# A change to a kernel

A Trainium2 kernel in raw Bass. Each change is traced through the code before it is run; then its result is given, and at the end why.

## The inputs

From the reference program:

~~~python
D_MODEL = 1024
BATCH = 1
SEQ = 256
DEPTH = 1
HQ_A = 8
HKV_A = 2
DH_A = 64
WINDOW = 128
BLOCK_A = 128
H_B = 4
DK_B = 128
DV_B = 256
GK_RANK = 16
GATE_NORMALIZER = 16.0
CHUNK_B = 64
SUB_B = 16
D_FF = 2816
CONV_W = 3
EPS = 1e-6
QA_W = HQ_A * DH_A
KVA_W = HKV_A * DH_A
QKB_W = H_B * DK_B
VB_W = H_B * DV_B
SPLITS = (QA_W, KVA_W, KVA_W, QKB_W, QKB_W, VB_W, VB_W, GK_RANK, D_MODEL, D_MODEL)
IN_W = QA_W + 2 * KVA_W + 2 * QKB_W + 2 * VB_W + GK_RANK + 2 * D_MODEL
DEPTH_2 = 2
N_EVEN = (DEPTH_2 + 1) // 2
N_ODD = DEPTH_2 // 2
POOL_WINDOWS = (2, 4, 8, 16)
POOL_GROUPS = len(POOL_WINDOWS)
POOL_GROUP_DIM = D_MODEL // POOL_GROUPS
SSM_EXPAND = 2
SSM_D_INNER = SSM_EXPAND * D_MODEL
SSM_HEAD_DIM = 64
SSM_N_HEADS = SSM_D_INNER // SSM_HEAD_DIM
SSM_N_GROUPS = 8
SSM_HEADS_PER_GROUP = SSM_N_HEADS // SSM_N_GROUPS
SSM_D_STATE = 128
SSM_CONV = 4
SSM_CHUNK = 128
SSM_BC_DIM = SSM_N_GROUPS * SSM_D_STATE
SSM_CONV_DIM = SSM_D_INNER + 2 * SSM_BC_DIM
N_EXPERTS = 8
def setup_inputs(seed=0):
    out = dict(first_inputs(seed))
    for name, value in second_inputs(seed + 1).items():
        if name != "x":
            out[name + "_2"] = value
    return out
def setup_inputs(seed=0):
    import zlib
    import numpy as np
    out = dict(_drawn_inputs(seed))
    spreads = {}
    factors = {'q_norm_g': 2.897, 'k_norm_g': 3.176, 'sinks': 9.761, 'conv_b': 2.866}
    for name, (base, spread) in spreads.items():
        noise = np.random.default_rng([zlib.crc32(name.encode()), seed]).standard_normal(out[name].shape)
        drawn = base * np.exp(spread * noise) if base else spread * noise
        out[name] = jnp.asarray(drawn.astype(out[name].dtype))
    for name, factor in factors.items():
        out[name] = (out[name] * factor).astype(out[name].dtype)
    return out
~~~

## The kernel

This version passes the check below. Parts that the changes do not touch are left out, as marked.

~~~python
import concourse.bass as bass
from concourse import mybir
from contextlib import ExitStack
F32 = mybir.dt.float32
F32R = mybir.dt.float32r
BF16 = mybir.dt.bfloat16
I32 = mybir.dt.int32
ALU = mybir.AluOpType
ACT = mybir.ActivationFunctionType
AX = mybir.AxisListType
P = 128
S = 256
T = S // P
D = 1024
DC = D // P
EPS, SSM_EPS = 1e-6, 1e-5
QA, KVA, QKB, VB, GKR = 512, 128, 512, 1024, 16
# ... lines 18 to 20 left out
C_KA, C_VA, C_QB = QA, QA + KVA, QA + 2 * KVA
# ... lines 22 to 24 left out
C_GA = C_GK + GKR
# ... lines 26 to 30 left out
DI, BC, NH, NG, HPG, HD = 2048, 1024, 32, 8, 4, 64
# ... lines 32 to 36 left out
UC = 2048
RAW, SPL = 6, 3
WB = 512
def schedule():
    first, at = {}, 0
# ... lines 42 to 46 left out
UNIT = schedule()
# ... lines 48 to 50 left out
TURN = {}
_at = 0
for _name, _n in TURNS:
    TURN[_name] = _at
# ... lines 55 to 60 left out
def block_kernel(nc, I, out, stop="all"):
    ctx = ExitStack()
    with ctx:
        def sb(name, shape, dt=F32):
            return ctx.enter_context(nc.sbuf_tensor(name, shape, dt))
        def sem(name):
            return ctx.enter_context(nc.semaphore(name))
# ... lines 68 to 83 left out
        w_hi = sb("w_hi", [P, SPL, UC], F32R)
        w_lo = sb("w_lo", [P, SPL, UC], F32R)
        a0_hi = sb("a0_hi", [P, DC, S], F32R)
        a0_lo = sb("a0_lo", [P, DC, S], F32R)
        a1_hi = sb("a1_hi", [P, DC, S], F32R)
        a1_lo = sb("a1_lo", [P, DC, S], F32R)
        x = sb("x_res", [P, T, D])
        arena = sb("arena", [P, 15496])
        vec = sb("vec", [P, 3 * P])
# ... lines 93 to 95 left out
        stat = sb("stat", [P, 64])
# ... lines 97 to 100 left out
        ident, upper, lower, ones = (cst[:, k * P:(k + 1) * P] for k in range(4))
# ... lines 102 to 105 left out
        ss, sd, rstd = stat[:, 0:2], stat[:, 2:4], stat[:, 4:6]
# ... lines 107 to 116 left out
        V_MIX, V_FFN, V_CB, V_CW, V_BGK, V_G2, V_QG, V_KG, VA_N = 0, 8, 16, 38, 104, 108, 110, 111, 112
        V_POOL, V_DENSE, V_SSD, V_MOE, V_GN, V_SCB = (P + n for n in (0, 8, 16, 24, 32, 48))
        VB_N = 80
        V_SCW = 2 * P
        TMP = 11808
# ... lines 122 to 125 left out
        ps = [ctx.enter_context(nc.psum_tensor(f"ps{b}", [P, 512], F32)) for b in range(8)]
        raw_full = [sem(f"raw_full{k}") for k in range(RAW)]
        hi_done, lo_done, unit_used = sem("hi_done"), sem("lo_done"), sem("unit_used")
        s_x, s_vrow, s_rowv, s_small = sem("s_x"), sem("s_vrow"), sem("s_rowv"), sem("s_small")
        s_const, s_out = sem("s_const"), sem("s_out")
        s_vecT, s_vec = sem("s_vecT"), sem("s_vec")
# ... lines 132 to 137 stand in the diff
                self.eng, self.sem, self.n, self.base, self.per = eng, sem(name), 0, rounds, per
            def link(self, ins):
                self.n += 1
                ins.then_inc(self.sem, 1)
                self.eng.wait_ge(self.sem, self.base * self.per + self.n)
# ... lines 143 to 150 left out
        def used(u, rounds=0):
            return RAW * rounds + u + 1
        def load(sp, u, src, rounds=0, part=None):
# ... lines 154 to 159 left out
        def split_hi(act, u, rounds=0):
# ... lines 161 to 163 left out
            if u >= SPL:
                act.wait_ge(unit_used, RAW * rounds + u - SPL + 1)
            nc.scalar.activation(w_hi[:, u % SPL, :], raw[:, u % RAW, :], ACT.Copy).then_inc(hi_done, 1)
        def split_lo(dve, u, rounds=0):
# ... lines 168 to 170 left out
            nc.vector.tensor_tensor(w_lo[:, u % SPL, :], raw[:, u % RAW, :], w_hi[:, u % SPL, :].bitcast(F32),
                                    ALU.subtract).then_inc(lo_done, 1)
        def mm3(o, lh, ll, rh, rl, start, stop):
            nc.tensor.matmul(o, lh, rh, start=start, stop=False, skip_group_check=True)
            nc.tensor.matmul(o, lh, rl, start=False, stop=False, skip_group_check=True)
# ... lines 176 to 187 stand in the diff
                                   w_hi[:, slot, cols], w_lo[:, slot, cols], kc == 0, kc == DC - 1)
# ... lines 189 to 200 stand in the diff
                                   kc == 0 and f % 2 == 0, kc == DC - 1)
                last.then_inc(unit_used, 1)
        def mm_down(pe, u, src_hi, src_lo, banks, first, last_one, rounds=0, tiles=T, nk=2):
            pe.wait_ge(lo_done, RAW * rounds + u + 1)
            slot = u % SPL
            for k in range(nk):
                for t in range(tiles):
                    lh, ll = src_hi[:, k, t * P:(t + 1) * P], src_lo[:, k, t * P:(t + 1) * P]
                    for half in range(2):
                        cols = slice(k * D + half * 512, k * D + (half + 1) * 512)
# ... lines 211 to 271 stand in the diff
            return at
        def chunks_two(b0, b1):
            def at(c, n):
                buf, c = (b0, c) if c < DC else (b1, c - DC)
                return buf[:, c, :] if n == 1 else buf[:, c:c + n, :]
            return at
# ... lines 278 to 280 left out
        AT_BANKS = ((4,), (5,), (6, 7), (4, 5))
# ... lines 282 to 286 left out
        ya = z[:, :, 0:QA]
# ... lines 288 to 301 left out
        g_o = region(TMP, T, D)
        merged = z[:, :, C_QB:C_QB + D]
        f_acc, f_sg, f_p = region(0, 4, S), region(1024, 4, S), region(2048, 4, S)
        p_band, p_inv, p_tmp, p_scale = region(3072, 4, 3 * P), region(4608, 4, P), region(5120, 4 * WB), region(8192, D)
        cv = region(0, XBCC, S)
        zs = region(0, T, DI)
        xs = region(8192, T, DI)
# ... lines 309 to 323 left out
        m_hT = region(0, DC, S)
# ... lines 325 to 349 left out
        r_T, r_h, r_lg, r_m, r_e, r_g, r_rank, r_tab, r_diag, r_bc = (
            sem("r_" + k) for k in ("T", "h", "lg", "m", "e", "g", "rank", "tab", "diag", "bc"))
# ... lines 352 to 358 left out
            def link(ins):
                n[0] += 1
                ins.then_inc(s_const, 1)
                pool.wait_ge(s_const, n[0])
# ... lines 363 to 573 left out
        def _(act):
# ... lines 575 to 600 left out
            norm_act(act, "mix", C)
            act.wait_ge(s_vecT, 1)
            nc.scalar.activation(vec[:, 0:VA_N], ps[7][:, 0:VA_N], ACT.Copy)
# ... lines 604 to 610 stand in the diff
            def in_block(b, rounds, cols, n=WB):
                for u in (u0 + 2 * b + 2, u0 + 2 * b + 3):
                    split_hi(act, u, rounds)
                act.wait_ge(unit_used, used(u0 + 2 * b + 1, rounds))
                nc.scalar.activation(z[:, 0, cols], ps[2 * (b % 3)][:, 0:n], ACT.Copy).then_inc(z_act, 1)
# ... lines 616 to 618 left out
            def at_copy_turned():
                act.wait_ge(at_T, 1)
                for c in range(5):
                    g = V_QG if c < 4 else V_KG
                    last = nc.scalar.activation(at_qkT[:, c, :], ps[4 + c // 2][:, (c % 2) * S:(c % 2 + 1) * S], ACT.Copy,
                                                scale=vec[:, g:g + 1])
# ... lines 625 to 639 left out
            for v in range(12, 24):
# ... lines 641 to 660 left out
                if v % 2:
                    b = v // 2
                    n = min(WB, IN_W - b * WB)
                    act.wait_ge(unit_used, used(u0 + v))
# ... lines 665 to 671 stand in the diff
                nc.scalar.activation(g_k[:, t, :, :], ps[2 + t][:, :].rearrange("p (h i) -> p h i", h=HB), ACT.Copy)
            nc.scalar.activation(g_lrT[0:GKR, :, :], ps[4][0:GKR, 0:S].rearrange("p (t i) -> p t i", t=T),
                                 ACT.Copy).then_inc(gl_c, 1)
# ... lines 675 to 677 left out
            nc.scalar.activation(g_qe, g_qe, ACT.Ln, bias=1.0).then_inc(gl_l, 1)
            nc.scalar.activation(z[:, :, C_GA:C_GA + 2 * D], z[:, :, C_GA:C_GA + 2 * D], ACT.Sigmoid).then_inc(br_g, 1)
            for n in range(T * LEVELS):
                act.wait_ge(gl_d, n + 1)
                nc.scalar.activation(g_f[n % 4], g_f[n % 4], ACT.Exp, scale=1.0 / GATE_NORM).then_inc(gl_e, 1)
# ... lines 683 to 687 left out
            nc.scalar.activation(g_kdT, ps[4][:, :].rearrange("p (h i) -> p h i", h=HB), ACT.Copy).then_inc(gl_kc, 1)
# ... lines 689 to 694 left out
            for t in range(T):
                for hh in range(HB):
                    last = nc.scalar.activation(junk[:, hh * DVB:(hh + 1) * DVB],
                                                ps[4 + 2 * t + hh // 2][:, (hh % 2) * DVB:(hh % 2 + 1) * DVB],
# ... lines 699 to 714 stand in the diff
                                                    ACT.Identity, scale=taps[:, 2, fc:fc + 1],
                                                    bias=taps[:, 4, fc:fc + 1])
                        if fc % 2 == 1:
                            last.then_inc(f_tap, 1)
                def step(us, rounds, gate_unit, i, nf=4, dst=0, hi=True):
                    split_hi(act, us[0], rounds)
                    split_hi(act, us[1], rounds)
                    act.wait_ge(unit_used, used(gate_unit, rounds))
# ... lines 723 to 738 left out
                    nc.scalar.activation(a1_hi[:, dst:dst + nf, :], f_p[:, 0:nf, :], ACT.Copy).then_inc(f_hi, 1)
# ... lines 740 to 745 left out
            if level >= 1:
# ... lines 747 to 760 stand in the diff
                act.wait_ge(sd_y, 1)
                C.link(nc.scalar.activation(lg2, lgt, ACT.Abs))
                C.link(nc.scalar.activation(lg2, lg2, ACT.Exp, scale=-1.0))
                nc.scalar.activation(lg2, lg2, ACT.Ln, bias=1.0).then_inc(sd_l, 1)
                split_hi(act, X0 + 2)
                def conv_block(b, rounds, blk, chunk):
                    split_hi(act, X0 + 2 * b + 3, rounds)
                    act.wait_ge(unit_used, used(X0 + 2 * b + 1, rounds))
                    act.wait_ge(c_vec, blk + 1)
                    for fc in range(4):
                        last = nc.scalar.activation(c_acc[:, fc, :], ps[2 * (b % 3) + fc // 2][:, (fc % 2) * S:(fc % 2 + 1) * S],
                                                    ACT.Identity, scale=taps[:, 3, fc:fc + 1],
                                                    bias=taps[:, 4, fc:fc + 1])
# ... lines 774 to 797 left out
                for k in range(2 * NG):
# ... lines 799 to 802 left out
                    for r in range(HPG):
                        hd = t * NH + HPG * g + r
                        last = nc.scalar.activation(s_ex[k % 2][:, r, :], ps[k % 2][:, r * P:(r + 1) * P], ACT.Relu,
                                                    scale=-1.0, bias=acs[:, hd:hd + 1])
                    C.link(last)
                    nc.scalar.activation(s_ex[k % 2], s_ex[k % 2], ACT.Exp, scale=-1.0).then_inc(st_ex, 1)
                    if k % 2 == 0:
                        act.wait_ge(st_s, k // 2 + 1)
                        nc.scalar.activation(s_st, ps[6][:, 0:256].rearrange("p (r e) -> p r e", r=HPG),
                                             ACT.Copy).then_inc(st_sc, 1)
# ... lines 813 to 831 stand in the diff
                for k in range(2):
                    last = nc.scalar.activation(m_bc[:, 2 * k:2 * k + 2, :],
                                                ps[2 + k][:, :].rearrange("p (a s) -> p a s", a=2), ACT.Copy)
# ... lines 835 to 850 left out
                with act.Fori(0, n_tasks) as i:
# ... lines 852 to 872 left out
                    act.wait_ge(unit_used, RAW * n + (M0 + 6))
# ... lines 874 to 876 left out
                act.wait_ge(x_new, 4 * n_tasks + UPD["ssd"])
                norm_act(act, "final", C)
        @block.vector
        def _(dve):
# ... lines 881 to 887 stand in the diff
            def in_block(b, rounds, cols, n=WB):
                for u in (u0 + 2 * b + 2, u0 + 2 * b + 3):
                    split_lo(dve, u, rounds)
                dve.wait_ge(unit_used, used(u0 + 2 * b + 1, rounds))
                nc.vector.tensor_copy(z[:, 1, cols], ps[2 * (b % 3) + 1][:, 0:n]).then_inc(z_dve, 1)
# ... lines 893 to 937 left out
            for v in range(12, 24):
# ... lines 939 to 954 left out
                if v % 2:
                    b = v // 2
# ... lines 957 to 963 stand in the diff
                                               .rearrange("p (t i) -> p t i", t=T),
                                               vec[:, V_BGK + hh:V_BGK + hh + 1], None, ALU.add))
# ... lines 966 to 998 left out
            for t in range(T):
                for k in range(2):
                    last = (nc.vector.tensor_tensor(
                        g_o[:, t, k * 512:(k + 1) * 512].rearrange("p (h e) -> p h e", h=2),
                        ps[4 + 2 * t + k][:, :].rearrange("p (h e) -> p h e", h=2),
                        bcast(stat[:, 28 + 4 * t + 2 * k:30 + 4 * t + 2 * k], 2, DVB), ALU.mult))
# ... lines 1005 to 1011 stand in the diff
            dve.wait_ge(br_g, 1)
            dve.wait_ge(unit_used, used(u0 + 1))
            for t in range(T):
                for half in range(2):
                    cols = slice(C_GA + half * 512, C_GA + (half + 1) * 512)
# ... lines 1017 to 1021 left out
            dve.wait_ge(unit_used, used(UNIT["wb"] + 3))
            for t in range(T):
                for half in range(2):
                    at = slice(half * 512, (half + 1) * 512)
                    gb = z[:, t, C_GB + half * 512:C_GB + (half + 1) * 512]
# ... lines 1027 to 1047 stand in the diff
                        for w in range(CONV_W):
                            nc.vector.tensor_copy(taps[:, w, 0:nf], vec[:, bass.ds(i * 4 + (V_CW + w * FFC), nf)])
                        nc.vector.tensor_copy(taps[:, 4, 0:nf], vec[:, bass.ds(i * 4 + V_CB, nf)]).then_inc(f_vec, 1)
# ... lines 1051 to 1072 left out
                    dve.wait_ge(unit_used, used(up_unit, rounds))
# ... lines 1074 to 1078 left out
                    nc.vector.tensor_tensor(a1_lo[:, dst:dst + nf, :], f_p[:, 0:nf, :],
                                            a1_hi[:, dst:dst + nf, :].bitcast(F32), ALU.subtract).then_inc(f_lo, 1)
                step([u0 + 2, u0 + 3, u0 + 4, u0 + 5], 0, u0 + 3, 0)
                with dve.Fori(0, 4) as i:
                    step([u0 + 6 + k for k in range(6)], i, u0 + 9, i + 1)
# ... lines 1084 to 1090 stand in the diff
                dve.wait_ge(s_const, N_CONST)
                dve.wait_ge(pl_band, 4)
# ... lines 1093 to 1095 left out
                C.link(nc.vector.reciprocal(p_inv, p_inv))
                C.link(nc.vector.tensor_tensor(p_band[:, :, 0:P], p_band[:, :, 0:P], p_inv, ALU.mult))
# ... lines 1098 to 1108 stand in the diff
                        C.link(nc.vector.tensor_tensor(o, ps[4 + 2 * t + half][:, :], p_scale[:, at], ALU.mult))
                        nc.vector.tensor_tensor(x[:, t, at], x[:, t, at], o, ALU.add).then_inc(x_new, 1)
            if level >= 3:
                ffn(1)
# ... lines 1113 to 1119 stand in the diff
                                        ps[6][:, 0:T * NH].rearrange("p (t h) -> p t h", t=T),
                                        bcast(dt_bias, 1, T), ALU.add).then_inc(sd_y, 1)
# ... lines 1122 to 1127 left out
                def block_taps(blk):
                    for w in range(SCONV):
                        nc.vector.tensor_copy(taps[:, w, 0:4], vec[:, bass.ds(blk * 4 + (V_SCW + w * XBCC), 4)])
                    nc.vector.tensor_copy(taps[:, 4, 0:4], vec[:, bass.ds(blk * 4 + V_SCB, 4)]).then_inc(c_vec, 1)
# ... lines 1132 to 1190 left out
                        accumulate(k - 1)
                accumulate(2 * NG - 1)
# ... lines 1193 to 1207 stand in the diff
                R = [m_rt[:, k, :] for k in range(20)]
# ... lines 1209 to 1297 left out
                with dve.Fori(0, n_tasks) as i:
# ... lines 1299 to 1317 left out
                    for t in range(T):
                        for half in range(2):
                            at = slice(half * 512, (half + 1) * 512)
# ... lines 1321 to 1329 left out
        def _(pe):
            pe.wait_ge(s_const, N_CONST)
            pe.wait_ge(s_vrow, 16 * 17)
# ... lines 1333 to 1340 stand in the diff
            for b in range(3, 6):
                pe.wait_ge(z_act, b - 2)
                pe.wait_ge(z_dve, b - 2)
                mm_rows(pe, u0 + 2 * b, ps[2 * (b - 3):2 * (b - 3) + 2])
            def at_turn():
# ... lines 1346 to 1348 left out
                for c in range(5):
                    for t in range(T):
                        at = (c % 2) * S + t * P
                        last = nc.tensor.transpose(ps[4 + c // 2][:, at:at + P], at_qn[:, t, c * P:(c + 1) * P], ident)
                last.then_inc(at_T, 1)
            def at_scores(step):
# ... lines 1355 to 1360 left out
                for c in range(4):
                    bank, at = AT_BANKS[step][c * w // 512], c * w % 512
# ... lines 1363 to 1411 left out
                    at_values(3)
            pe.wait_ge(at_y, 2)
# ... lines 1414 to 1420 stand in the diff
                        nc.tensor.transpose(ps[2 * kk + t][:, hh * P:(hh + 1) * P],
                                            z[:, t, C_QB + kk * QKB + hh * P:C_QB + kk * QKB + (hh + 1) * P], ident)
# ... lines 1423 to 1455 left out
            for t in range(T):
                for hh in range(HB):
                    o = ps[4 + 2 * t + hh // 2][:, (hh % 2) * DVB:(hh % 2 + 1) * DVB]
                    last = nc.tensor.matmul(o, g_acc[:, t, hh, :], z[:, t, C_VB + hh * DVB:C_VB + (hh + 1) * DVB],
                                            start=True, stop=(t == 0))
                    if t:
# ... lines 1462 to 1484 stand in the diff
                        pe.wait_ge(f_lo, 6 * f + i + 1)
                    mm_down(pe, u, a1_hi[:, 0:2], a1_lo[:, 0:2], ps[4:8], first is True, False, rounds)
# ... lines 1487 to 1501 left out
                pe.wait_ge(f_mult, 6 * f + 5)
# ... lines 1503 to 1525 stand in the diff
                            c = 2 * g + k
                            cols = slice(c * 256, (c + 1) * 256)
# ... lines 1528 to 1541 stand in the diff
                        cols = slice(kc * NH, (kc + 1) * NH)
                        last = mm3(ps[6][:, t * NH:(t + 1) * NH], a0_hi[:, kc, t * P:(t + 1) * P],
                                   a0_lo[:, kc, t * P:(t + 1) * P], w_hi[:, D0 % SPL, cols], w_lo[:, D0 % SPL, cols],
                                   kc == 0, kc == DC - 1)
                last.then_inc(unit_used, 1)
# ... lines 1547 to 1607 left out
                for k in range(2 * NG):
                    tile_output(k)
# ... lines 1610 to 1631 stand in the diff
                                                start=(c == 0), stop=(c == DC - 1))
# ... lines 1633 to 1655 left out
                def project(u, bank, rounds):
                    for half in range(2):
                        pe.wait_ge(lo_done, RAW * rounds + (M0 + u + half + 1))
                        slot = (M0 + u + half) % SPL
                        for k in range(4):
                            kc = 4 * half + k
                            cols = slice(k * WB, (k + 1) * WB)
# ... lines 1663 to 1727 left out
~~~

## The check

Each version is built for the chip and then run in the instruction-level simulator with its race detector on. The run must end, and the outputs must be finite and agree with the reference within bounds. A version can fail by a data race, a semaphore race, a deadlock, NaN or inf, wrong values, a read of memory that it has not written, or a refusal by the build. The simulator fills memory that was never written with NaN and refuses most reads of bytes that still belong to an earlier tile.

## Change 1, to the kernel above

~~~diff
--- before.py
+++ after.py
@@ -132,6 +132,7 @@
         x_new, sq_sum, h_ready = sem("x_new"), sem("sq_sum"), sem("h_ready")
         turned, turn_hi, turn_lo = sem("turned"), sem("turn_hi"), sem("turn_lo")
         z_act, z_dve = sem("z_act"), sem("z_dve")
+        tile_done = sem("tile_done")
         N_CONST = 10 + 4 * 7
         class Chain:
             def __init__(self, eng, name, rounds=0, per=0):
@@ -176,12 +177,12 @@
             return nc.tensor.matmul(o, ll, rh, start=False, stop=stop, skip_group_check=True)
         def mm_rows(pe, u, banks, rounds=0, n=WB, halves=(0, 1), turn=None):
             for half in halves:
-                if turn:
-                    pe.wait_ge(turn_lo, TURN[turn] + 2 * half + 2)
                 pe.wait_ge(lo_done, RAW * rounds + u + half + 1)
                 slot = (u + half) % SPL
                 for k in range(4):
                     kc = 4 * half + k
+                    if turn:
+                        pe.wait_ge(turn_lo, 2 * TURN[turn] + kc + 1)
                     for t in range(T):
                         cols = slice(k * n, (k + 1) * n)
                         last = mm3(banks[t][:, 0:n], a0_hi[:, kc, t * P:(t + 1) * P], a0_lo[:, kc, t * P:(t + 1) * P],
@@ -189,12 +190,12 @@
                 last.then_inc(unit_used, 1)
         def mm_cols(pe, u, outs, rounds=0, n=WB, turn=None):
             for half in range(2):
-                if turn:
-                    pe.wait_ge(turn_lo, TURN[turn] + 2 * half + 2)
                 pe.wait_ge(lo_done, RAW * rounds + u + half + 1)
                 slot = (u + half) % SPL
                 for k in range(4):
                     kc = 4 * half + k
+                    if turn:
+                        pe.wait_ge(turn_lo, 2 * TURN[turn] + kc + 1)
                     for f in range(n // P):
                         cols = slice(k * n + f * P, k * n + (f + 1) * P)
                         last = mm3(outs[f], w_hi[:, slot, cols], w_lo[:, slot, cols], a0_hi[:, kc, :], a0_lo[:, kc, :],
@@ -211,61 +212,90 @@
                         mm = mm3(banks[2 * t + half][:, :], lh, ll, w_hi[:, slot, cols], w_lo[:, slot, cols],
                                  first and k == 0, last_one and k == nk - 1)
             mm.then_inc(unit_used, 1)
-        def norm_stat(act, width, eps):
-            nc.scalar.activation(sd, ss, ACT.Sqrt, scale=1.0 / width, bias=eps).then_inc(sq_sum, 1)
+        def mm_down_last(pe, u, src_hi, src_lo, banks, nk=2):
+            pe.wait_ge(lo_done, u + 1)
+            slot = u % SPL
+            for t in range(T):
+                for k in range(nk):
+                    lh, ll = src_hi[:, k, t * P:(t + 1) * P], src_lo[:, k, t * P:(t + 1) * P]
+                    for half in range(2):
+                        cols = slice(k * D + half * 512, k * D + (half + 1) * 512)
+                        mm = mm3(banks[2 * t + half][:, :], lh, ll, w_hi[:, slot, cols], w_lo[:, slot, cols],
+                                 False, k == nk - 1)
+                mm.then_inc(unit_used if t else tile_done, 1)
+        def sqrt_table(act):
+            nc.scalar.activation(stat[:, 6:7], ident[:, 0:1], ACT.Sqrt)
         NORMS = ["mix", "ffn0", "pool", "ffn1", "ssd", "moe", "final"]
         def norm_act(act, name, chain):
             n = NORMS.index(name)
             if name == "mix":
                 act.wait_ge(s_x, 16)
+            else:
+                sqrt_table(act)
             for t in range(T):
                 if name not in ("mix", "final"):
                     act.wait_ge(x_new, 4 * n - 2 + 2 * t)
                 chain.link(nc.scalar.activation(junk, x[:, t, :], ACT.Square, accum_out=ss[:, t:t + 1]))
-            norm_stat(act, D, EPS)
+                nc.scalar.activation(sd[:, t:t + 1], ss[:, t:t + 1], ACT.Sqrt, scale=1.0 / D, bias=EPS).then_inc(sq_sum, 1)
         def norm_dve(dve, name, chain):
             n = NORMS.index(name)
-            dve.wait_ge(sq_sum, n + 1 + (1 if name in ("moe", "final") else 0))
-            chain.link(nc.vector.reciprocal(rstd, sd))
-            if name == "final":
-                return
-            nc.vector.tensor_scalar(h[:, 0, :], x[:, 0, :], rstd[:, 0:1], None, ALU.mult)
-            nc.vector.tensor_scalar(h[:, 1, :], x[:, 1, :], rstd[:, 1:2], None, ALU.mult).then_inc(h_ready, 1)
+            for t in range(T):
+                dve.wait_ge(sq_sum, T * (n + (1 if name in ("moe", "final") else 0)) + t + 1)
+                chain.link(nc.vector.reciprocal(rstd[:, t:t + 1], sd[:, t:t + 1]))
+                if name != "final":
+                    nc.vector.tensor_scalar(h[:, t, :], x[:, t, :], rstd[:, t:t + 1], None, ALU.mult).then_inc(h_ready, 1)
+        def turn_at(c):
+            at = (c // 4 % 2) * S
+            return ps[c % 4][:, at:at + S]
+        def turn_norm_pe(pe, name, done):
+            for t in range(T):
+                pe.wait_ge(h_ready, T * NORMS.index(name) + t + 1)
+                for b in range(4):
+                    for c in (b, b + 4):
+                        last = nc.tensor.transpose(turn_at(c)[:, t * P:(t + 1) * P], h[:, t, c * P:(c + 1) * P], ident)
+                    if t == T - 1:
+                        last.then_inc(done, 1)
+        def turn_gain_pe(pe, name, src, chunks):
+            for q in range(chunks // 8):
+                for b in range(4):
+                    if q:
+                        pe.wait_ge(turn_lo, 2 * TURN[name] + 8 * (q - 1) + b + 5)
+                    for c in (8 * q + b, 8 * q + b + 4):
+                        for t in range(T):
+                            last = nc.tensor.transpose(turn_at(c)[:, t * P:(t + 1) * P], src[:, t, c * P:(c + 1) * P],
+                                                       ident)
+                    last.then_inc(turned, 1)
         def turn_pe(pe, name, src, chunks):
             for b in range(chunks // 2):
-                g = TURN[name] + b
-                if b >= 4:
-                    pe.wait_ge(turn_lo, g - 3)
                 for c in (2 * b, 2 * b + 1):
                     for t in range(T):
                         at = (c % 2) * S + t * P
-                        last = nc.tensor.transpose(ps[b % 4][:, at:at + P], src[:, t, c * P:(c + 1) * P], ident)
+                        last = nc.tensor.transpose(ps[b][:, at:at + P], src[:, t, c * P:(c + 1) * P], ident)
                 last.then_inc(turned, 1)
-        def turn_act(act, name, dst_hi, chunks, gain):
+        def turn_act(act, name, dst_hi, chunks):
             for b in range(chunks // 2):
                 act.wait_ge(turned, TURN[name] + b + 1)
-                if gain is None:
-                    last = nc.scalar.activation(dst_hi(2 * b, 2), ps[b % 4][:, :].rearrange("p (c s) -> p c s", c=2),
-                                                ACT.Copy)
+                nc.scalar.activation(dst_hi(2 * b, 2), ps[b][:, :].rearrange("p (c s) -> p c s", c=2),
+                                     ACT.Copy).then_inc(turn_hi, 2)
+        def turn_gain_act(act, name, dst_hi, chunks, gain):
+            for c in range(chunks):
+                if c % 8 < 4:
+                    act.wait_ge(turned, TURN[name] + 4 * (c // 8) + c % 4 + 1)
                 else:
-                    for c in (2 * b, 2 * b + 1):
-                        g = gain(c)
-                        last = nc.scalar.activation(dst_hi(c, 1), ps[b % 4][:, (c % 2) * S:(c % 2 + 1) * S], ACT.Copy,
-                                                    scale=vec[:, g:g + 1])
-                last.then_inc(turn_hi, 1)
-        def turn_dve(dve, name, dst_hi, dst_lo, chunks, gain):
+                    act.wait_ge(turn_lo, 2 * TURN[name] + c - 3)
+                g = gain(c)
+                nc.scalar.activation(dst_hi(c, 1), turn_at(c), ACT.Copy, scale=vec[:, g:g + 1]).then_inc(turn_hi, 1)
+        def turn_dve(dve, name, dst_hi, dst_lo, chunks):
             for b in range(chunks // 2):
-                dve.wait_ge(turn_hi, TURN[name] + b + 1)
-                if gain is None:
-                    last = nc.vector.tensor_tensor(dst_lo(2 * b, 2), ps[b % 4][:, :].rearrange("p (c s) -> p c s", c=2),
-                                                   dst_hi(2 * b, 2).bitcast(F32), ALU.subtract)
-                else:
-                    for c in (2 * b, 2 * b + 1):
-                        g = gain(c)
-                        last = nc.vector.scalar_tensor_tensor(dst_lo(c, 1), ps[b % 4][:, (c % 2) * S:(c % 2 + 1) * S],
-                                                              vec[:, g:g + 1], dst_hi(c, 1).bitcast(F32),
-                                                              ALU.mult, ALU.subtract)
-                last.then_inc(turn_lo, 1)
+                dve.wait_ge(turn_hi, 2 * (TURN[name] + b + 1))
+                nc.vector.tensor_tensor(dst_lo(2 * b, 2), ps[b][:, :].rearrange("p (c s) -> p c s", c=2),
+                                        dst_hi(2 * b, 2).bitcast(F32), ALU.subtract).then_inc(turn_lo, 2)
+        def turn_gain_dve(dve, name, dst_hi, dst_lo, chunks, gain):
+            for c in range(chunks):
+                dve.wait_ge(turn_hi, 2 * TURN[name] + c + 1)
+                g = gain(c)
+                nc.vector.scalar_tensor_tensor(dst_lo(c, 1), turn_at(c), vec[:, g:g + 1], dst_hi(c, 1).bitcast(F32),
+                                               ALU.mult, ALU.subtract).then_inc(turn_lo, 1)
         def chunks_of(buf):
             def at(c, n):
                 return buf[:, c, :] if n == 1 else buf[:, c:c + n, :]
@@ -604,7 +634,7 @@
             nc.scalar.activation(vec[:, P:P + VB_N], ps[7][:, P:P + VB_N], ACT.Copy)
             nc.scalar.activation(vec[:, 2 * P:3 * P], ps[7][:, 2 * P:3 * P], ACT.Copy).then_inc(s_vec, 1)
             act.wait_ge(s_vec, 1)
-            turn_act(act, "mix", chunks_of(a0_hi), DC, lambda c: V_MIX + c)
+            turn_gain_act(act, "mix", chunks_of(a0_hi), DC, lambda c: V_MIX + c)
             u0 = UNIT["in"]
             for u in range(2):
                 split_hi(act, u0 + u)
@@ -665,7 +695,7 @@
                     nc.scalar.activation(z[:, 0, b * WB:b * WB + n], ps[2 * (b % 2)][:, 0:n], ACT.Copy).then_inc(z_act, 1)
             act.wait_ge(z_dve, 12)
             nc.scalar.activation(z[:, :, C_RB:C_RB + VB], z[:, :, C_RB:C_RB + VB], ACT.Silu).then_inc(gl_r, 1)
-            turn_act(act, "ya", chunks_of(a1_hi), 4, None)
+            turn_act(act, "ya", chunks_of(a1_hi), 4)
             act.wait_ge(gl_T, 1)
             for t in range(T):
                 nc.scalar.mul(g_q[:, t, :, :], ps[t][:, :].rearrange("p (h i) -> p h i", h=HB), DKB ** -0.5)
@@ -699,16 +729,16 @@
                                                 ACT.Square, accum_out=stat[:, 8 + 4 * t + hh:9 + 4 * t + hh])
                 C.link(last)
             nc.scalar.activation(stat[:, 28:36], stat[:, 8:16], ACT.Sqrt, scale=1.0 / DVB, bias=EPS).then_inc(gl_sd, 1)
-            turn_act(act, "yb", chunks_of(a0_hi), DC, lambda c: V_G2 + c % 2)
+            turn_gain_act(act, "yb", chunks_of(a0_hi), DC, lambda c: V_G2 + c % 2)
             u0 = UNIT["wa"]
             for u in range(2, 12):
                 split_hi(act, u0 + u)
                 if u == 7:
-                    turn_act(act, "merged", chunks_of(a1_hi), DC, None)
+                    turn_act(act, "merged", chunks_of(a1_hi), DC)
             def ffn(f):
                 u0 = UNIT[f"ffn{f}"]
                 norm_act(act, f"ffn{f}", C)
-                turn_act(act, f"ffn{f}", chunks_of(a0_hi), DC, lambda c: (V_FFN if f == 0 else V_DENSE) + c)
+                turn_gain_act(act, f"ffn{f}", chunks_of(a0_hi), DC, lambda c: (V_FFN if f == 0 else V_DENSE) + c)
                 def first_tap(i, nf=4):
                     for fc in range(nf):
                         last = nc.scalar.activation(f_acc[:, fc, :], ps[fc // 2][:, (fc % 2) * S:(fc % 2 + 1) * S],
@@ -747,14 +777,14 @@
                 ffn(0)
             if level >= 2:
                 norm_act(act, "pool", C)
-                turn_act(act, "pooled", chunks_of(a1_hi), DC, lambda c: V_POOL + c)
+                turn_gain_act(act, "pooled", chunks_of(a1_hi), DC, lambda c: V_POOL + c)
                 split_hi(act, UNIT["ffn1"] + 1)
             if level >= 3:
                 ffn(1)
             if level >= 4:
                 D0, X0, Z0, O0 = UNIT["dt"], UNIT["xbc"], UNIT["z"], UNIT["sout"]
                 norm_act(act, "ssd", C)
-                turn_act(act, "ssd", chunks_of(a0_hi), DC, lambda c: V_SSD + c)
+                turn_gain_act(act, "ssd", chunks_of(a0_hi), DC, lambda c: V_SSD + c)
                 split_hi(act, X0 + 1)
                 act.wait_ge(gl_g, 1)
                 nc.scalar.activation(ea[:, 0:NH], a_log, ACT.Exp)
@@ -813,19 +843,18 @@
                 act.wait_ge(sy_gated, 1)
                 for t in range(T):
                     C.link(nc.scalar.activation(ssd_junk, xs[:, t, :], ACT.Square, accum_out=ss[:, t:t + 1]))
-                norm_stat(act, DI, SSM_EPS)
-                turn_act(act, "y", chunks_two(a0_hi, a1_hi), 2 * DC, lambda c: V_GN + c)
+                nc.scalar.activation(sd, ss, ACT.Sqrt, scale=1.0 / DI, bias=SSM_EPS).then_inc(sq_sum, T)
+                turn_gain_act(act, "y", chunks_two(a0_hi, a1_hi), 2 * DC, lambda c: V_GN + c)
                 for u in range(3, 8):
                     split_hi(act, O0 + u)
             if level >= 5:
                 M0 = UNIT["moe"]
                 norm_act(act, "moe", C)
-                for b in range(4):
-                    act.wait_ge(r_T, b + 1)
-                    for c in (2 * b, 2 * b + 1):
-                        last = nc.scalar.activation(m_hT[:, c, :], ps[b][:, (c % 2) * S:(c % 2 + 1) * S], ACT.Copy,
-                                                    scale=vec[:, V_MOE + c:V_MOE + c + 1])
-                    last.then_inc(r_h, 1)
+                for c in range(DC):
+                    if c < 4:
+                        act.wait_ge(r_T, c + 1)
+                    last = nc.scalar.activation(m_hT[:, c, :], turn_at(c), ACT.Copy, scale=vec[:, V_MOE + c:V_MOE + c + 1])
+                last.then_inc(r_h, 1)
                 act.wait_ge(r_m, 1)
                 nc.scalar.activation(m_rt[:, 20, 0:T], m_rt[:, 20, 0:T], ACT.Exp).then_inc(r_e, 1)
                 act.wait_ge(r_bc, 1)
@@ -881,7 +910,7 @@
             C = Chain(dve, "dve_chain")
             norm_dve(dve, "mix", C)
             dve.wait_ge(s_vec, 1)
-            turn_dve(dve, "mix", chunks_of(a0_hi), chunks_of(a0_lo), DC, lambda c: V_MIX + c)
+            turn_gain_dve(dve, "mix", chunks_of(a0_hi), chunks_of(a0_lo), DC, lambda c: V_MIX + c)
             u0 = UNIT["in"]
             for u in range(2):
                 split_lo(dve, u0 + u)
@@ -957,7 +986,7 @@
                     n = min(WB, IN_W - b * WB)
                     dve.wait_ge(unit_used, used(u0 + v))
                     nc.vector.tensor_copy(z[:, 1, b * WB:b * WB + n], ps[2 * (b % 2) + 1][:, 0:n]).then_inc(z_dve, 1)
-            turn_dve(dve, "ya", chunks_of(a1_hi), chunks_of(a1_lo), 4, None)
+            turn_dve(dve, "ya", chunks_of(a1_hi), chunks_of(a1_lo), 4)
             dve.wait_ge(gl_g, 1)
             for hh in range(HB):
                 last = (nc.vector.tensor_scalar(g_e[:, :, hh, :], ps[5 + hh // 2][:, (hh % 2) * S:(hh % 2 + 1) * S]
@@ -1005,7 +1034,7 @@
             C.link(last)
             dve.wait_ge(gl_r, 1)
             nc.vector.tensor_tensor(g_o, g_o, z[:, :, C_RB:C_RB + VB], ALU.mult).then_inc(gl_yb, 1)
-            turn_dve(dve, "yb", chunks_of(a0_hi), chunks_of(a0_lo), DC, lambda c: V_G2 + c % 2)
+            turn_gain_dve(dve, "yb", chunks_of(a0_hi), chunks_of(a0_lo), DC, lambda c: V_G2 + c % 2)
             u0 = UNIT["wa"]
             for u in range(2, 4):
                 split_lo(dve, u0 + u)
@@ -1027,21 +1056,24 @@
                     C.link(nc.vector.tensor_tensor(gb, ps[2 * t + half][:, :], gb, ALU.mult))
                     last = nc.vector.tensor_tensor(merged[:, t, at], merged[:, t, at], gb, ALU.add)
             last.then_inc(br_m, 1)
-            turn_dve(dve, "merged", chunks_of(a1_hi), chunks_of(a1_lo), DC, None)
+            turn_dve(dve, "merged", chunks_of(a1_hi), chunks_of(a1_lo), DC)
             for u in range(8, 12):
                 split_lo(dve, u0 + u)
-            def update(u_last):
-                dve.wait_ge(unit_used, used(u_last))
+            def update(u_last, n):
                 for t in range(T):
+                    if t == 0:
+                        dve.wait_ge(tile_done, n)
+                    else:
+                        dve.wait_ge(unit_used, used(u_last))
                     for half in range(2):
                         at = slice(half * 512, (half + 1) * 512)
                         nc.vector.tensor_tensor(x[:, t, at], x[:, t, at], ps[4 + 2 * t + half][:, :],
                                                 ALU.add).then_inc(x_new, 1)
-            update(UNIT["wo"] + 3)
+            update(UNIT["wo"] + 3, 1)
             def ffn(f):
                 u0 = UNIT[f"ffn{f}"]
                 norm_dve(dve, f"ffn{f}", C)
-                turn_dve(dve, f"ffn{f}", chunks_of(a0_hi), chunks_of(a0_lo), DC,
+                turn_gain_dve(dve, f"ffn{f}", chunks_of(a0_hi), chunks_of(a0_lo), DC,
                          lambda c: (V_FFN if f == 0 else V_DENSE) + c)
                 def step(us, rounds, up_unit, i, nf=4, dst=0):
                     if f == 0:
@@ -1084,7 +1116,7 @@
                 step([u0 + 30, u0 + 31], 0, u0 + 29, 5, 2, 4)
                 for u in range(32, 35):
                     split_lo(dve, u0 + u)
-                update(u0 + 32)
+                update(u0 + 32, 2 + 2 * f)
             if level >= 1:
                 ffn(0)
             if level >= 2:
@@ -1098,11 +1130,14 @@
                 nc.vector.tensor_tensor(p_band[:, :, 0:P], p_band[:, :, 0:P], bcast(ident, 1, 4),
                                         ALU.subtract).then_inc(pl_ready, 1)
                 norm_dve(dve, "pool", C)
-                turn_dve(dve, "pooled", chunks_of(a1_hi), chunks_of(a1_lo), DC, lambda c: V_POOL + c)
+                turn_gain_dve(dve, "pooled", chunks_of(a1_hi), chunks_of(a1_lo), DC, lambda c: V_POOL + c)
                 split_lo(dve, UNIT["ffn1"] + 1)
                 dve.wait_ge(pool_in, 16)
-                dve.wait_ge(unit_used, used(UNIT["pool"]))
                 for t in range(T):
+                    if t == 0:
+                        dve.wait_ge(tile_done, 3)
+                    else:
+                        dve.wait_ge(unit_used, used(UNIT["pool"]))
                     for half in range(2):
                         at = slice(half * 512, (half + 1) * 512)
                         o = p_tmp[:, (2 * t + half) * 512:(2 * t + half + 1) * 512]
@@ -1113,7 +1148,7 @@
             if level >= 4:
                 D0, X0, Z0, O0 = UNIT["dt"], UNIT["xbc"], UNIT["z"], UNIT["sout"]
                 norm_dve(dve, "ssd", C)
-                turn_dve(dve, "ssd", chunks_of(a0_hi), chunks_of(a0_lo), DC, lambda c: V_SSD + c)
+                turn_gain_dve(dve, "ssd", chunks_of(a0_hi), chunks_of(a0_lo), DC, lambda c: V_SSD + c)
                 split_lo(dve, X0 + 1)
                 dve.wait_ge(unit_used, used(D0))
                 nc.vector.tensor_tensor(lgt.rearrange("p (t h) -> p t h", t=T),
@@ -1193,15 +1228,15 @@
                 dve.wait_ge(st_acc, 2 * NG)
                 dve.wait_ge(zs_done, 4)
                 nc.vector.tensor_tensor(xs, xs, zs, ALU.mult).then_inc(sy_gated, 1)
-                dve.wait_ge(sq_sum, 6)
+                dve.wait_ge(sq_sum, 12)
                 C.link(nc.vector.reciprocal(rstd, sd))
                 for t in range(T):
                     last = nc.vector.tensor_scalar(xs[:, t, :], xs[:, t, :], rstd[:, t:t + 1], None, ALU.mult)
                 last.then_inc(sy_done, 1)
-                turn_dve(dve, "y", chunks_two(a0_hi, a1_hi), chunks_two(a0_lo, a1_lo), 2 * DC, lambda c: V_GN + c)
+                turn_gain_dve(dve, "y", chunks_two(a0_hi, a1_hi), chunks_two(a0_lo, a1_lo), 2 * DC, lambda c: V_GN + c)
                 for u in range(3, 8):
                     split_lo(dve, O0 + u)
-                update(O0 + 7)
+                update(O0 + 7, 5)
             if level >= 5:
                 M0 = UNIT["moe"]
                 norm_dve(dve, "moe", C)
@@ -1333,8 +1368,7 @@
             nc.tensor.transpose(ps[7][:, 0:VA_N], vrow[0:VA_N, 0, :], ident[0:VA_N, 0:VA_N])
             nc.tensor.transpose(ps[7][:, P:P + VB_N], vrow[0:VB_N, 1, :], ident[0:VB_N, 0:VB_N])
             nc.tensor.transpose(ps[7][:, 2 * P:3 * P], vrow[:, 2, :], ident).then_inc(s_vecT, 1)
-            pe.wait_ge(h_ready, 1)
-            turn_pe(pe, "mix", h, DC)
+            turn_norm_pe(pe, "mix", turned)
             u0 = UNIT["in"]
             for b in range(3):
                 mm_rows(pe, u0 + 2 * b, ps[2 * b:2 * b + 2], turn="mix" if b == 0 else None)
@@ -1414,7 +1448,7 @@
             pe.wait_ge(z_act, 12)
             pe.wait_ge(z_dve, 12)
             turn_pe(pe, "ya", ya, 4)
-            pe.wait_ge(turn_lo, TURN["ya"] + 2)
+            pe.wait_ge(turn_lo, 2 * (TURN["ya"] + 2))
             for t in range(T):
                 for hh in range(HB):
                     for kk in range(2):
@@ -1462,23 +1496,26 @@
                         last = nc.tensor.matmul(o, g_e[:, 1, hh, :], g_s0[:, hh, :], start=False, stop=True)
             last.then_inc(gl_o, 1)
             pe.wait_ge(gl_yb, 1)
-            turn_pe(pe, "yb", g_o, DC)
+            turn_gain_pe(pe, "yb", g_o, DC)
             for k in range(2):
                 mm_down(pe, UNIT["wa"] + k, a1_hi[:, 2 * k:2 * k + 2], a1_lo[:, 2 * k:2 * k + 2], ps[4:8], k == 0, k == 1)
-            pe.wait_ge(turn_lo, TURN["yb"] + 4)
+            pe.wait_ge(turn_lo, 2 * (TURN["yb"] + 4))
             for k in range(4):
                 mm_down(pe, UNIT["wb"] + k, a0_hi[:, 2 * k:2 * k + 2], a0_lo[:, 2 * k:2 * k + 2], ps[0:4], k == 0, k == 3)
             pe.wait_ge(br_m, 1)
             turn_pe(pe, "merged", merged, DC)
             for k in range(4):
-                pe.wait_ge(turn_lo, TURN["merged"] + k + 1)
-                mm_down(pe, UNIT["wo"] + k, a1_hi[:, 2 * k:2 * k + 2], a1_lo[:, 2 * k:2 * k + 2], ps[4:8], k == 0, k == 3)
+                pe.wait_ge(turn_lo, 2 * (TURN["merged"] + k + 1))
+                at = slice(2 * k, 2 * k + 2)
+                if k < 3:
+                    mm_down(pe, UNIT["wo"] + k, a1_hi[:, at], a1_lo[:, at], ps[4:8], k == 0, False)
+                else:
+                    mm_down_last(pe, UNIT["wo"] + k, a1_hi[:, at], a1_lo[:, at], ps[4:8])
             def two_to_a_bank(b0):
                 return [ps[b0 + f // 2][:, (f % 2) * S:(f % 2 + 1) * S] for f in range(4)]
             def ffn(f):
                 u0 = UNIT[f"ffn{f}"]
-                pe.wait_ge(h_ready, 2 + 2 * f)
-                turn_pe(pe, f"ffn{f}", h, DC)
+                turn_norm_pe(pe, f"ffn{f}", turned)
                 gate, up = two_to_a_bank(0), two_to_a_bank(2)
                 def down(u, i, first, last, rounds=0):
                     if first is not None:
@@ -1503,23 +1540,25 @@
                 mm_cols(pe, u0 + 28, [gate[0], gate[1], up[0], up[1]])
                 down(u0 + 30, 4, False, False)
                 pe.wait_ge(f_lo, 6 * f + 6)
-                mm_down(pe, u0 + 32, a1_hi[:, 4:6], a1_lo[:, 4:6], ps[4:8], False, True)
+                mm_down_last(pe, u0 + 32, a1_hi[:, 4:6], a1_lo[:, 4:6], ps[4:8])
             if level >= 1:
                 ffn(0)
             if level >= 2:
-                pe.wait_ge(h_ready, 3)
                 pe.wait_ge(pl_ready, 1)
-                for g in range(4):
-                    for c in (2 * g, 2 * g + 1):
-                        at = (c % 2) * S
-                        nc.tensor.matmul(ps[g][:, at:at + S], h[:, 0, c * P:(c + 1) * P], p_band[:, g, 0:S],
-                                         start=(c % 2 == 0), stop=False, skip_group_check=True)
-                        last = nc.tensor.matmul(ps[g][:, at + P:at + S], h[:, 1, c * P:(c + 1) * P], p_band[:, g, S:3 * P],
+                pe.wait_ge(h_ready, T * NORMS.index("pool") + 1)
+                for b in range(4):
+                    for c in (b, b + 4):
+                        nc.tensor.matmul(turn_at(c), h[:, 0, c * P:(c + 1) * P], p_band[:, c // 2, 0:S],
+                                         start=(c < 4), stop=False, skip_group_check=True)
+                pe.wait_ge(h_ready, T * NORMS.index("pool") + 2)
+                for b in range(4):
+                    for c in (b, b + 4):
+                        last = nc.tensor.matmul(turn_at(c)[:, P:S], h[:, 1, c * P:(c + 1) * P], p_band[:, c // 2, S:3 * P],
                                                 start=False, stop=True, skip_group_check=True)
                     last.then_inc(turned, 1)
                 u = UNIT["pool"]
                 pe.wait_ge(lo_done, u + 1)
-                pe.wait_ge(turn_lo, TURN["pooled"] + 4)
+                pe.wait_ge(turn_lo, 2 * (TURN["pooled"] + 4))
                 for t in range(T):
                     for g in range(4):
                         for k in range(2):
@@ -1528,14 +1567,13 @@
                             last = mm3(ps[4 + 2 * t + g // 2][:, (g % 2) * 256:(g % 2 + 1) * 256],
                                        a1_hi[:, c, t * P:(t + 1) * P], a1_lo[:, c, t * P:(t + 1) * P],
                                        w_hi[:, u % SPL, cols], w_lo[:, u % SPL, cols], k == 0, k == 1)
-                last.then_inc(unit_used, 1)
+                    last.then_inc(unit_used if t else tile_done, 1)
             if level >= 3:
                 ffn(1)
             if level >= 4:
                 D0, X0, Z0, O0 = UNIT["dt"], UNIT["xbc"], UNIT["z"], UNIT["sout"]
-                pe.wait_ge(h_ready, 5)
-                turn_pe(pe, "ssd", h, DC)
-                pe.wait_ge(turn_lo, TURN["ssd"] + 4)
+                turn_norm_pe(pe, "ssd", turned)
+                pe.wait_ge(turn_lo, 2 * (TURN["ssd"] + 4))
                 pe.wait_ge(lo_done, D0 + 1)
                 for t in range(T):
                     for kc in range(DC):
@@ -1610,22 +1648,19 @@
                     if k + 2 < 2 * NG:
                         tile_weights(k + 2)
                 pe.wait_ge(sy_done, 1)
-                turn_pe(pe, "y", xs, 2 * DC)
+                turn_gain_pe(pe, "y", xs, 2 * DC)
                 for k in range(8):
-                    pe.wait_ge(turn_lo, TURN["y"] + k + 1)
+                    pe.wait_ge(turn_lo, 2 * (TURN["y"] + k + 1))
                     hi, lo = (a0_hi, a0_lo) if k < 4 else (a1_hi, a1_lo)
                     at = slice(2 * (k % 4), 2 * (k % 4) + 2)
-                    mm_down(pe, O0 + k, hi[:, at], lo[:, at], ps[4:8], k == 0, k == 7)
+                    if k < 7:
+                        mm_down(pe, O0 + k, hi[:, at], lo[:, at], ps[4:8], k == 0, False)
+                    else:
+                        mm_down_last(pe, O0 + k, hi[:, at], lo[:, at], ps[4:8])
             if level >= 5:
                 M0 = UNIT["moe"]
-                pe.wait_ge(h_ready, 6)
-                for b in range(4):
-                    for c in (2 * b, 2 * b + 1):
-                        for t in range(T):
-                            at = (c % 2) * S + t * P
-                            last = nc.tensor.transpose(ps[b][:, at:at + P], h[:, t, c * P:(c + 1) * P], ident)
-                    last.then_inc(r_T, 1)
-                pe.wait_ge(r_h, 4)
+                turn_norm_pe(pe, "moe", r_T)
+                pe.wait_ge(r_h, 1)
                 for t in range(T):
                     for c in range(DC):
                         last = nc.tensor.matmul(ps[4][:, t * NE:(t + 1) * NE], m_hT[:, c, t * P:(t + 1) * P], wr[:, c, :],
~~~

### Trace

1. Hunks in order.
- New semaphore `tile_done`.
- `mm_rows`, `mm_cols`: the `turn_lo` wait moves inside the kc loop and becomes `2 * TURN[turn] + kc + 1`.
- New `mm_down_last` runs t outermost: tile 0 increments `tile_done`, tile 1 `unit_used`.
- `sqrt_table` writes stat column 6. `norm_act`, `norm_dve`: one `sq_sum` and one `h_ready` per tile.
- `turn_at(c)`: bank c % 4, half (c // 4) % 2. `turn_norm_pe`, `turn_gain_*` use it; `turn_pe/act/dve` keep pairs (2b, 2b+1) in bank b. `turn_hi`, `turn_lo` now count chunks.
- Call sites mix, yb, ffn, pooled, ssd, y: renamed helpers; ya and merged keep `turn_pe/act/dve`, without the gain argument; doubled `turn_lo` targets.
- `update(u_last, n)` and the pool update wait on `tile_done` for tile 0. y's `sq_sum` target is 12.
- Pool matmuls: new chunk order and start flags. MoE: `r_T` per bank, a single `r_h` increment.

2. `sq_sum` counts. T = 2. mix gives 1, 2; ffn0 3, 4; pool 5, 6; ffn1 7, 8; ssd 9, 10. y adds 2, giving 12, and its wait is 12. moe waits 2·6 + t + 1 = 13, 14; final waits 15, 16. The increments agree.

3. `h_ready` and `tile_done`. PE waits T·n + t + 1: mix 1, 2; ffn0 3, 4; pool 5, 6; moe 11, 12, and DVE makes one increment per tile with final making none. `tile_done` runs wo 1, ffn0 2, pool 3, ffn1 4, sout 5, as the `update` arguments say. `2 + 2 * f` yields 2 and 4.

4. Does tile 0's update meet PE in a bank? `mm_down_last` at t=0 writes banks 4 and 5, then `tile_done`; t=1 writes 6 and 7. DVE reads `ps[4 + 2 * t + half]`, so 4 and 5 for t=0. MATMULs complete in order, so `tile_done` covers the earlier down products too. The bank sets are disjoint.

5. Can ACT square a tile before its update lands? The wait is `4 * n - 2 + 2 * t`: for n=1, 2 then 4, with two increments per tile. That matches. The Sqrt reads `ss` only after `chain.link`. The reciprocal is linked before the scale of h. DVE's h[:,0] overwrite follows `tile_done`, hence earlier PE transposes of h. Stat column 6 lies outside `ss, sd, rstd`; whether another name holds it is in lines left out.

6. Gain turn, ACT against DVE. DVE chunk c waits `turn_hi` ≥ base + c + 1. ACT chunk 4 (bank 0, upper half) waits `turn_lo` ≥ base + 1, meaning DVE is finished with chunk 0 in bank 0. Chunk 7 waits base + 4, DVE finished with chunk 3. At c=8 of y, ACT waits `turned` TURN + 5; PE's q=1, b=0 waited base + 5, i.e. DVE chunk 4 finished. At c=15 ACT waits base + 12, chunk 11. ACT and DVE never hold one bank at once.

7. Pool bits. For bank 0, c=0 has start=True and clears the bank's bits; c=4 has start=False and overwrites clear bits; the h[:,1] matmuls then add on columns P:S. Groups: `c // 2` gives 0 and 2 for c = 0 and 4. The values hold. PE waits for all eight chunks before the projection, which uses banks 4 to 7.

8. Now the finer wait in the consumers of a turn: which bank does the first product write, and who still reads there? Under the old layout, half 0 waited for two batches, exactly chunks 0 to 3 in banks 0 and 1, so those banks were wholly read. Under `turn_at`, bank 0 holds chunks 0 and 4, bank 1 holds 1 and 5. Both are free only after `turn_lo` reaches base + 6.

9. mix: `mm_rows(..., ps[0:2], turn="mix")` writes banks 0 and 1 at kc=0, whose turn wait is `turn_lo` ≥ 1. That alone leaves chunks 4 and 5 unread. However, the earlier `pe.wait_ge(lo_done, ...)` needs unit `in`+0, and DVE issues `split_lo(dve, u0 + u)` for u = 0, 1 after the whole `turn_gain_dve(dve, "mix", ...)`. VectorE is strict FIFO by the Trainium skill's TensorE page, so this increment follows DVE's chunk 7. mix is shielded by program order.

10. ffn0: does the same shield exist? DVE runs, from u0 = UNIT["wa"], `for u in range(8, 12): split_lo(dve, u0 + u)` before `update(UNIT["wo"] + 3, 1)`. wa, wb and wo have 2 + 4 + 4 = 10 units, so offsets 10 and 11 are ffn0's units 0 and 1 in that order. This agrees with the first `step([u0 + 2, u0 + 3, ...])`, which begins at unit 2. So `lo_done` for ffn0's first product is met before ffn0's norm begins. No shield there.

11. What does PE do at ffn0? `turn_norm_pe` puts chunks in banks 0 to 3 and the last tile raises `turned` per bank. Then `gate, up = two_to_a_bank(0), two_to_a_bank(2)`. The call of the first gate product is in lines left out. `mm_cols` has the turn wait, though, and no hunk touches an explicit `turn_lo` wait in ffn; an untouched old-scale one would be weaker still, TURN + 4 against a base of 2·TURN. With TURN[ffn0] = 4 + 2 + 4 + 4 = 14 if the order is as called, base is 28.

12. Run it: kc=0 waits `turn_lo` ≥ 29, met when DVE finishes chunk 0. f=0 writes ps[0] columns 0:256 with start, f=1 writes ps[0] columns 256:512, f=2 and 3 write ps[1]. Chunk 4 sits in ps[0] 256:512. ACT's read of chunk 4 is released by that very value 29, and DVE's read of it comes later still, at `turn_hi` 33. Nothing orders either read with PE's write. ps[1] is similar: DVE has yet to read chunk 1, let alone chunk 5. The first gate product therefore shares bank and quadrants with live readers, and overwrites chunks 4 and 5 before they are taken.

13. Could PE be held otherwise? The kc=4 wait (base + 5) would need chunk 4, but kc=0 to 3 have written the bank already. The weights are split, and PE has no other printed wait. The PSUM page of the Trainium skill calls two engines in one bank × quadrant a collision, reads included. ffn1 repeats the pattern: its unit 0 comes from `range(32, 35)` and unit 1 from before its norm.

14. Remaining places. yb sends wa to banks 4 to 7 and waits for all 8 before banks 0 to 3. merged, ssd, y and moe either write banks 4 to 7 or wait for the full turn. A left-out user of `r_h` cannot be checked.

15. Weighing: the counters and split tiles hold; the turn layout and the per-chunk wait contradict each other in ffn0. The unordered pair arises on every schedule and is met before any output is compared, so wrong values rank behind it. The forecast is a data race on PSUM bank 0 or 1, PE's first gate product against ACT's or DVE's reads of the turned chunks. The residual doubt is the unseen gate call.

Verdict before the run: it fails with a data race (chance of passing: 10 in 100).

### Result

The version failed with a data race.

~~~text
PsumBankConflict: PSUM bank conflict (core 0): PE WRITE(ps1) and the earlier Activation READ(ps1) both use PSUM bank 1, partitions 0-31, and nothing orders them: the earlier instruction is Activation instruction #178 and engine PE is only synchronized with Activation instructions through #177.
Prior Instruction I-1257 : ACT Activation wait:S[turned]>=16 out=[dt.float32r@a0_hi_set+256:[[2048, 128], [1, 256]]] in=[dt.float32@ps1_set:[[512, 128], [1, 256]], 0, dt.float32@vec_set+9:[[384, 128], [1, 1]], 0] func=ActivationFunctionType.Copy  update:S[turn_hi]++1
Current Instruction I-4849 :  PE Matmult out=[dt.float32@ps1_set:[[512, 128], [1, 256]]] in=[dt.float32r@a0_hi_set:[[2048, 128], [1, 256]], dt.float32r@w_hi_set+2304:[[6144, 128], [1, 128]]] start_tensor_calc=True stop_tensor_calc=False tile_size=(128, 128) tile_position=(0, 0) 
~~~

## Trying a fix

Step 12 found this: PE's ps1 write is the f=2 gate product, and Activation #178 is chunk 1's read, with `turned` >= 16 matching TURN 14. `mm_cols` must start only after chunk 5, the last in banks 0 and 1. Step 9's ordering shields mix.

~~~diff
--- before.py
+++ after.py
@@ -196,5 +196,5 @@
                     kc = 4 * half + k
                     if turn:
-                        pe.wait_ge(turn_lo, 2 * TURN[turn] + kc + 1)
+                        pe.wait_ge(turn_lo, 2 * TURN[turn] + max(kc, 5) + 1)
                     for f in range(n // P):
                         cols = slice(k * n + f * P, k * n + (f + 1) * P)
~~~

The first gate product now waits for `turn_lo` 34, which follows both engines' reads of chunks 0, 1, 4 and 5; chunks 6 and 7 stay finer-grained and lie in banks 2 and 3. VectorE needs nothing from that product to reach 34, so no deadlock is expected. What remains is the unseen code: another `r_h` waiter, a holder of stat column 6, or a turned product into banks 2 or 3. These weigh less than the closed race. Chance of passing: 80 in 100.

The patched version passed the check.

The run confirms that the longer wait in `mm_cols` closes the reported race and that the count stays reachable; a chip was not tried. The patch cures the fault. It gives up the overlap of the products kc = 0 to 4 with the turn's chunks up to 5, and chunk 4 alone would free `ps[0]`. `mm_rows` keeps `2 * TURN[turn] + kc + 1`, safe for mix only through `lo_done`. The forecast's other worries rested on left-out lines.

## Why change 1 failed

The rule is in the message and in the Trainium skill's PSUM page: two engines on one bank and quadrant need an order, reads included. Before the change, the first half's wait covered two whole batches, so both banks of the gate product had been read. On a chip the two accesses could meet in one bank and raise a collision error, and a turned chunk could be overwritten before it is read (not run).

The trace in hindsight. The forecast was right. Steps 8 and 10 to 12 decided it. The pair reported is in bank 1, PE's write against ACT's read of chunk 1. For that bank step 12 named DVE's reads of chunks 1 and 5, which are unordered too, but not ACT's read of chunk 1; it dwelt on chunk 4 in bank 0, which is also unordered.

Steps 10, 11 and 13 rested on left-out lines: the unit order, the gate call and TURN = 14. The result settles TURN, the gate call's bank and slot 1, which fits unit 24 + 10 = 34 mod 3. Step 13's second fault, in ffn1, goes through the same `mm_cols` wait if its gate call is alike, so the patched version covers it too. That ffn1 alone would fail was not run.

To carry over. When a wait is cut from a batch to one chunk, or chunks are laid out anew over PSUM banks, list the chunks that may still be unread in every bank that the products released by the wait will write, and find what orders each of those reads before the write. That the operand is ready is not enough.
